# A change to a kernel

A Trainium2 kernel in raw Bass. Each change is traced through the code before it is run; then its result is given, and at the end why.

## The inputs

From the reference program:

~~~python
D_MODEL = 1024
BATCH = 1
SEQ = 512
DEPTH = 2
GRID_W = 64
CTX_LEN = 256
NA_HEAD_DIM = 64
NA_HEADS = (D_MODEL // 2) // NA_HEAD_DIM
NA_WIDTH = NA_HEADS * NA_HEAD_DIM
NA_WIN_H = 8
NA_WIN_W = 16
NA_QBLK_W = 16
NA_KBLK_W = 32
RET_HEAD_DIM = 128
RET_HEADS = (D_MODEL // 2) // RET_HEAD_DIM
RET_WIDTH = RET_HEADS * RET_HEAD_DIM
RET_CHUNK = 128
MIX_WIDTH = NA_WIDTH + RET_WIDTH
IN_COLS = 3 * NA_WIDTH + 5 * RET_WIDTH
ROPE_BASE = 10000.0
N_EXPERTS = 32
N_GROUPS = 8
EXPERTS_PER_GROUP = N_EXPERTS // N_GROUPS
TOP_K = 2
D_FF_EXPERT = D_MODEL // 2
MOE_BLOCK = 128
NORM_EPS = 1e-6
NEG_INF = -1e30
kernel_name = 'hybrid_na_retention_moe_dit'
_drawn_inputs = setup_inputs
def setup_inputs(seed: int = 0) -> dict:
    key = jax.random.key(seed)
    ks = jax.random.split(key, 20)
    f32 = jnp.float32
    nrm = lambda k, shape, s: jax.random.normal(k, shape, f32) * s
    base_decay = np.log(-np.log(1.0 - 2.0 ** (-5.0 - np.arange(RET_HEADS)))).astype(np.float32)
    return {
        'x': nrm(ks[0], (BATCH, SEQ, D_MODEL), 1.0),
        'c': nrm(ks[1], (BATCH, D_MODEL), 1.0),
        'ctx': nrm(ks[2], (BATCH, CTX_LEN, D_MODEL), 1.0),
        'c_ctx': nrm(ks[3], (D_MODEL,), 1.0),
        'ada_w': nrm(ks[4], (DEPTH, D_MODEL, 6 * D_MODEL), 0.5 * D_MODEL ** -0.5),
        'ada_b': nrm(ks[5], (DEPTH, 6 * D_MODEL), 0.02),
        'norm_mix_w': 1.0 + nrm(ks[6], (DEPTH, D_MODEL), 0.02),
        'norm_ffn_w': 1.0 + nrm(ks[7], (DEPTH, D_MODEL), 0.02),
        'w_in': nrm(ks[8], (DEPTH, D_MODEL, IN_COLS), D_MODEL ** -0.5),
        'na_q_norm': 1.0 + nrm(ks[9], (DEPTH, NA_HEAD_DIM), 0.02),
        'na_k_norm': 1.0 + nrm(ks[10], (DEPTH, NA_HEAD_DIM), 0.02),
        'na_rpb': nrm(ks[11], (DEPTH, NA_HEADS, 2 * NA_WIN_H - 1, 2 * NA_WIN_W - 1), 0.02),
        'ret_decay': jnp.asarray(base_decay)[None, None, :] + nrm(ks[12], (DEPTH, 2, RET_HEADS), 0.05),
        'w_out': nrm(ks[13], (DEPTH, MIX_WIDTH, D_MODEL), MIX_WIDTH ** -0.5),
        'router_w': nrm(ks[14], (D_MODEL, N_EXPERTS), D_MODEL ** -0.5),
        'router_bias': nrm(ks[15], (N_EXPERTS,), 0.01),
        'exp_w_gate': nrm(ks[16], (DEPTH, N_EXPERTS, D_MODEL, D_FF_EXPERT), D_MODEL ** -0.5),
        'exp_w_up': nrm(ks[17], (DEPTH, N_EXPERTS, D_MODEL, D_FF_EXPERT), D_MODEL ** -0.5),
        'exp_w_down': nrm(ks[18], (DEPTH, N_EXPERTS, D_FF_EXPERT, D_MODEL), D_FF_EXPERT ** -0.5),
    }
def setup_inputs(seed=0):
    import zlib
    import numpy as np
    out = dict(_drawn_inputs(seed))
    spreads = {}
    factors = {'na_q_norm': 8.0, 'na_k_norm': 8.0, 'na_rpb': 21.483}
    for name, (base, spread) in spreads.items():
        noise = np.random.default_rng([zlib.crc32(name.encode()), seed]).standard_normal(out[name].shape)
        drawn = base * np.exp(spread * noise) if base else spread * noise
        out[name] = __import__('jax').numpy.asarray(drawn.astype(out[name].dtype))
    for name, factor in factors.items():
        out[name] = (out[name] * factor).astype(out[name].dtype)
    return out
~~~

## The kernel

This version passes the check below. Parts that the changes do not touch are left out, as marked.

~~~python
from contextlib import ExitStack
import math
import numpy as np
import concourse.bass as bass
from concourse import mybir
F32 = mybir.dt.float32
F32R = mybir.dt.float32r
I32 = mybir.dt.int32
ACT = mybir.ActivationFunctionType
ALU = mybir.AluOpType
AX = mybir.AxisListType
P = 128
DEPTH, D, SEQ, CTX = 2, 1024, 512, 256
ROWS, COLS = 8, 64
KD = D // P
LAT = SEQ // P
NT = (SEQ + CTX) // P
TOK = SEQ + CTX
NAH, NAD = 8, 64
RH, RD = 4, 128
CH = 512
WIN_W, KBLK, QBLK = 16, 32, 16
KSPAN = KBLK * ROWS
NE, NG, EPG = 32, 8, 4
FF = 512
NOV = 2 * TOK // P + 2
NBLK = NE + NOV
UNITS = 12
NO_ROW = 4095
BIG = 1.0e30
EPS = 1e-6
RET_EPS = 1e-5
K = 256
HC = 256
N_STEPS = 32
PIECES_AT = 10
TURNS_AT = 6
QA, KA, VA = 48 * K, 60 * K, 72 * K
QB, KB, VB, GF = 84 * K, 96 * K, 108 * K, 120 * K
ARENA = 134 * K
SMALL = 444
KSTART = [0, 8, 24, 32]
BIAS_TYPE = [0, 1, 1, 2]
BIAS_START = [0, -8, -16]
V_TILES = [[0, 1], [6, 7], [7, 8], [2, 3]]
V_PAD = 16
S_BANKS = [0, 1, 2, 7]
OUT_BANKS = [0, 1, 6, 7]
def counted(units, pred):
    n, out = 0, []
    for u in units:
        n += bool(pred(u))
        out.append(n)
    return out
def build(nc, A):
    stack = ExitStack()
    with stack:
        def sb(name, shape, dt=F32):
            return stack.enter_context(nc.sbuf_tensor(name, shape, dt))
        def sem(name):
            return stack.enter_context(nc.semaphore(name))
        def dram(name, shape, dt=F32):
            return nc.dram_tensor(name, shape, dt).ap()
        X = sb("X", [P, NT, D])
# ... lines 65 to 80 left out
        PS = [stack.enter_context(nc.psum_tensor(f"PS{i}", [P, 512], F32)) for i in range(8)]
        used = [0]
        def cut(n):
            used[0] += n
            return small[:, used[0] - n:used[0]]
# ... lines 86 to 110 left out
        def area(off, shape):
            n = int(np.prod(shape))
            names = "abc"[:len(shape)]
            v = arena[:, off:off + n]
            if len(shape) > 1:
                pat = f"p ({' '.join(names)}) -> p {' '.join(names)}"
                v = v.rearrange(pat, **{names[i]: shape[i] for i in range(len(shape))})
            return v
        def split(name, at, shape):
            return nc.alloc_sbuf_tensor_at(name, [P] + shape, F32R, offset=at)
# ... lines 121 to 171 left out
        def raw(s, u):
            if u < 8:
                return (wg, wu)[u // 4][s][:, 2 * (u % 4):2 * (u % 4) + 2, :]
            return wd[s][:, u - 8, :].rearrange("p (a b) -> p a b", a=2)
# ... lines 176 to 191 left out
        def rt(shape):
            n = int(np.prod(shape))
            i, o = divmod(r_at[0], D)
            if o + n > D:
                i, o = i + 1, 0
            r_at[0] = i * D + o + n
            v = bc[i][:, o:o + n]
            if len(shape) > 1:
                names = "abc"[:len(shape)]
                v = v.rearrange(f"p ({' '.join(names)}) -> p {' '.join(names)}",
                                **{names[k]: shape[k] for k in range(len(shape))})
            return v
# ... lines 204 to 230 left out
        N_CONST = 11
        NAMES = """ada_in0 ada_in1 ada_done rows_in mod_rows mod_out
# ... lines 233 to 243 left out
        KEPT = ("xg_in0", "xg_in1", "y_out", "gb_in", "next_in", "y_in0", "y_in1", "y_in2", "y_in3", "y_in4",
                "y_in5", "z_first", "z_gated", "comb_done")
        SEMS = {(None, n): sem(n) for n in NAMES if n not in KEPT}
# ... lines 247 to 249 left out
        def S(l, name):
            return SEMS[l if name in KEPT else None, name]
        steps = {"dve": 0, "act": 0, "pool": 0, "pe": 0}
        meetings = {}
        def chain(eng, which, s):
            def link(ins):
                ins.then_inc(s, 1)
                steps[which] += 1
                eng.wait_ge(s, steps[which])
            return link
        def meet(eng, who):
            meetings[who] = meetings.get(who, 0) + 1
            eng.drain().then_inc(met, 1)
            eng.wait_ge(met, 5 * meetings[who])
        def tiles(l):
            return NT if l < DEPTH - 1 else LAT
        KIND = ["norm", "norm", "v", "rope", "rope", "v", "gate", "gate"]
        def proj_pairs(l, c):
            return 3 if l < DEPTH - 1 or c in (1, 2, 4, 5) else 2
        def proj_slots(l):
            return [(w, p) for p in range(proj_pairs(l, 0)) for w in range(3)] \
                + [(w, p) for w in range(3, N_STEPS) for p in range(proj_pairs(l, w // 4))]
        def step_end(l, w):
            return max(s for s, x in enumerate(proj_slots(l)) if x[0] == w)
        def step_start(l, w):
            return min(s for s, x in enumerate(proj_slots(l)) if x[0] == w)
        def split_at(l):
            return {step_end(l, w - 3) + 2: w for w in range(3, N_STEPS)}
        def turns_at(l):
            with_row = [n for n, u in enumerate(proj_units(l)) if needs_row(u)]
            return {max(proj_units(l)[n][3] + 2, TURNS_AT + m): n for m, n in enumerate(with_row)}
        def proj_units(l):
            return [(w // 4, p, w // 2 % 2, s) for s, (w, p) in enumerate(proj_slots(l)) if w % 2]
        def unit_at(l):
            return {u[3]: n for n, u in enumerate(proj_units(l))}
        def proj_bank(u):
            return PS[3 * u[2] + u[1]]
        def last_in_bank(l, w, p):
            return max([n for n, u in enumerate(proj_units(l)) if u[1] == p and u[2] == w // 2 % 2
                        and 4 * u[0] + 2 * u[2] + 1 < w], default=None)
        def needs_row(u):
            return KIND[u[0]] in ("norm", "rope")
        def act_reads(u):
            return KIND[u[0]] in ("norm", "v", "gate")
        def dve_reads(u):
            return KIND[u[0]] == "gate"
        def ada_pieces(l):
            own = [(l, r, k) for r in range(0 if l == 0 else 1, 3) for k in range(KD)]
            return own + ([(l + 1, 0, k) for k in range(KD)] if l < DEPTH - 1 else [])
        def ada_start(l):
            return KD if l == 0 else 0
        def after_slot(l, s):
            p = (s - PIECES_AT) // 2 + ada_start(l)
            return p if s >= PIECES_AT and s % 2 == 0 and p < len(ada_pieces(l)) else None
        def piece_slot(l, p):
            return PIECES_AT + 2 * (p - ada_start(l))
        def na_units(l):
            out = []
            for hp in range(NAH // 2):
                for j in range(LAT):
                    for e in range(2):
                        out.append((hp, j, e, [(KSTART[j] * ROWS, KSPAN), (SEQ, CTX)], V_TILES[j] + [4, 5],
                                    BIAS_TYPE[j]))
                if l < DEPTH - 1:
                    for t in (4, 5):
                        for e in range(2):
                            out.append((hp, t, e, [(SEQ, CTX)], [4, 5], None))
            return out
        def na_outputs(l):
            nu = na_units(l)
            out = []
            for hp in range(NAH // 2):
                for t0, n in ((0, LAT),) + (((LAT, 2),) if l < DEPTH - 1 else ()):
                    out.append((hp, t0, n, max(i for i, u in enumerate(nu) if u[0] == hp and t0 <= u[1] < t0 + n)))
            return out
        def v_rows(vt):
            return va[:, vt, :] if vt < NT else va_shift[:, vt - NT, :]
        def na_bank(l, n):
            return [i for i, x in enumerate(na_outputs(l)) if n <= x[3]][0]
        def ret_groups(l):
            out = []
            for r in range(RH):
                out.append((r, True, range(0, LAT), range(0, NT)))
                if l < DEPTH - 1:
                    out.append((r, False, range(LAT, NT), range(LAT, NT)))
            return out
        def ret_bank(g, d):
            return PS[2 + 2 * (g % 3) + d]
        def ret_steps(l):
            return [(g, a, r, qts, kt, a == len(kts) - 1)
                    for g, (r, _, qts, kts) in enumerate(ret_groups(l)) for a, kt in enumerate(kts)]
        def ret_end(l, g):
            return [m for m, x in enumerate(ret_steps(l)) if x[0] == g][-1] + 1
        def last_groups(l):
            return 2 if l < DEPTH - 1 else 1
        def normed(group, d):
            r, _, qts, _ = group
            n = len(qts)
            at = (slice(None), slice(qts[0], qts[0] + n), slice(r * RD, (r + 1) * RD))
            return ofb[d][:, 0:n * P].rearrange("p (a b) -> p a b", a=n), (gf, gb)[d][at], mix[at]
        block = stack.enter_context(nc.Block())
        @block.sync
        def _(sp):
            def const(dst, src):
                sp.dma_start(dst, src).then_inc(const_in, 16)
            def piece(l, p):
                ll, r, k = ada_pieces(l)[p]
                if p >= 2:
                    sp.wait_ge(S(l, "ada_done"), p - 1)
                if p % 2 and p in (ada_start(l), ada_start(l) + 1) and p >= ada_start(l):
                    sp.wait_ge(S(l, "hrow_ready"), NT)
                sp.dma_start(ada_w[p % 2], A["ada_w"][ll][k * P:(k + 1) * P, 2048 * r:2048 * (r + 1)]
                             .rearrange("p (j x) -> p j x", x=CH)).then_inc(S(l, f"ada_in{p % 2}"), 16)
            def store_rows(l, q):
                ll, r, _ = ada_pieces(l)[q * KD]
                sp.wait_ge(S(l, "mod_rows"), q + 1)
                sp.dma_start(mod_d[ll][r], rows[:, q % 3, :]).then_inc(S(l, "mod_out"), 16)
            def load_mod(l, dst, i, q):
                src = mod_d[l][q // 2].rearrange("(j s) x -> s j x", s=32)[i, 2 * (q % 2):2 * (q % 2) + 2, :]
                return sp.dma_start(dst.rearrange("p (a b) -> p a b", a=2), src.partition_broadcast(P))
# ... lines 370 to 373 left out
            def load_x(tiles_, ready):
                for t in tiles_:
                    src = A["x"][t * P:(t + 1) * P, :] if t < LAT else A["ctx"][(t - LAT) * P:(t - LAT + 1) * P, :]
                    sp.dma_start(X[:, t, :], src).then_inc(ready, 16)
            store_rows(0, 0)
# ... lines 379 to 397 left out
            def load_w(l, w):
                sp.dma_start(wc[w % 3], A["w_in"][l, w]).then_inc(S(l, f"wc_in{w % 3}"), 16)
            for l in range(DEPTH):
# ... lines 401 to 411 left out
                if l:
                    sp.wait_ge(S(l - 1, "comb_done"), tiles(l - 1))
                first = 3 * l + (0 if l == 0 else 1)
                for q in range(q0, n_parts):
                    sp.dma_start(rows[:, q % 3, :], A["ada_b"][first + q]).then_inc(S(l, "rows_in"), 16)
# ... lines 417 to 458 left out
                def expert_gate(s, e):
                    sp.dma_start(wg[s], A["exp_w_gate"][l, e].rearrange("(k p) n -> p k n", p=P))\
                        .then_inc(S(l, f"wg_in{s}"), 16)
                def expert_up(s, e):
                    sp.dma_start(wu[s], A["exp_w_up"][l, e].rearrange("(k p) n -> p k n", p=P))\
                        .then_inc(S(l, f"wu_in{s}"), 16)
                def expert_down(s, e):
                    sp.dma_start(wd[s], A["exp_w_down"][l, e].rearrange("(k p) n -> p k n", p=P))\
                        .then_inc(S(l, f"wd_in{s}"), 16)
# ... lines 468 to 511 left out
        def _(pool):
# ... lines 513 to 516 left out
            for l in range(DEPTH):
                def shift_row(t):
                    pool.wait_ge(S(l, "hrow_scaled"), t + 1)
                    pool.tensor_tensor(hrow1[t % 2], hrow1[t % 2], bc[1 if t < LAT else 3][:, :], ALU.add)\
                        .then_inc(S(l, "hrow_ready"), 1)
                for t in range(NT):
# ... lines 523 to 541 left out
                def mask_bias(what, heads):
                    pool.wait_ge(S(l, what), 16 * len(heads))
                    for h in heads:
                        pool.tensor_tensor(bias[h], bias[h], mask, ALU.add).then_inc(S(l, "bias_ready"), 1)
# ... lines 546 to 582 left out
                def gather(s, column, cp_count):
                    pool.tensor_copy(idx_slot[s][:, :], token[:, column]).then_inc(S(l, f"idx_cp{s}"), 1)
                    pool.wait_ge(S(l, f"idx_cp{s}"), cp_count)
                    pool.sem_inc(pool_passed, 1)
                    pool.indirect_dma_start(xg[s], None, h_d, bass.IndirectOffsetOnAxis(ap=idx_slot[s][:, :], axis=0),
                                            bounds_check=TOK - 1, oob_is_err=False)\
                        .then_inc(S(l, f"xg_in{s}"), 16)
# ... lines 590 to 594 left out
                def store(column, s, count):
                    pool.tensor_copy(y_idx[s], y_place[:, column]).then_inc(S(l, "y_idx_cp"), 1)
                    pool.wait_ge(S(l, "y_idx_cp"), count)
                    pool.sem_inc(pool_passed, 1)
                    pool.indirect_dma_start(y_d, bass.IndirectOffsetOnAxis(ap=y_idx[s], axis=0), yb[s], None,
                                            bounds_check=2 * TOK - 1, oob_is_err=False)\
                        .then_inc(S(l, "y_out"), 16)
                def store_last(b, s):
                    pool.wait_ge(S(l, "y_out"), 16 * b + 16)
                    pool.sem_inc(S(l, "yb_free"), 1)
                    pool.wait_ge(S(l, "y_copied"), 2 * b + 2)
                    store(bass.ds(b, 1), s, b + 2)
# ... lines 607 to 624 left out
        def _(pe):
            for l in range(DEPTH):
                def ada_piece(p):
                    ll, r, k = ada_pieces(l)[p]
                    q = p // KD
                    if k == 0 and q >= 1:
                        pe.wait_ge(S(l, "mod_rows"), q)
                    pe.wait_ge(S(l, f"ada_in{p % 2}"), 16 * (p // 2 + 1))
                    for j in range(4):
                        mm = pe.matmul(PS[7][32 * j:32 * j + 32, :], sc32[:, k, :], ada_w[p % 2][:, j, :],
                                       start=(k == 0), stop=(k == KD - 1), skip_group_check=True)
                    mm.then_inc(S(l, "ada_done"), 1)
# ... lines 637 to 642 left out
                def rows_to_T(t, row, banks, done, evacs):
                    for half in range(2):
                        u = 2 * t + half
                        if u >= len(banks):
                            for evac in evacs:
                                pe.wait_ge(evac, u - len(banks) + 1)
                        for i in range(4):
                            c = (half * 4 + i) * P
                            mm = pe.transpose(PS[banks[u % len(banks)]][:, i * P:(i + 1) * P], row[:, c:c + P],
                                              ident[:, :])
                        mm.then_inc(done, 1)
                def turn_h(t):
                    pe.wait_ge(S(l, "hrow_ready"), t + 1)
                    rows_to_T(t, hrow1[t % 2], [6, 7], S(l, "tr_done"), [S(l, "hT_ready"), S(l, "hlo_ready")])
                units, slots, at, turns, splits = proj_units(l), proj_slots(l), unit_at(l), turns_at(l), split_at(l)
                n_act, n_dve, n_row = (counted(units, f) for f in (act_reads, dve_reads, needs_row))
                def turn(n):
                    m = n_row[n] - 1
                    pe.wait_ge(S(l, "row_ready"), m + 1)
                    if m >= 1:
                        pe.wait_ge(S(l, "trow_evac"), m)
                    for i in range(4):
                        f, tile = divmod(i, 2)
                        o = tile * HC + f * P
                        mm = pe.transpose(PS[6][:, i * P:(i + 1) * P], rowbuf[m % 2][:, o:o + P], ident[:, :])
                    mm.then_inc(S(l, "trow_done"), 1)
                turn_h(0)
                turn_h(1)
                for s, (w, p) in enumerate(slots):
# ... lines 672 to 674 left out
                    if w == 0:
                        pe.wait_ge(S(l, "hT_ready"), 4 * p + 4)
                        pe.wait_ge(S(l, "hlo_ready"), 4 * p + 4)
                    before = last_in_bank(l, w, p) if w % 2 == 0 else None
                    if before is not None:
                        if n_act[before]:
# ... lines 681 to 719 left out
                def turn_p(n):
                    tiles_ = nu[n][4]
                    pe.wait_ge(S(l, "diag_ready"), n + 1)
                    if n >= 2:
                        pe.wait_ge(S(l, "pt_evac"), n - 1)
                    for i in range(len(tiles_)):
                        mm = pe.matmul(PS[3 + n % 2][:, i * P:(i + 1) * P], pexp[n % 2][:, i * P:(i + 1) * P],
                                       diag[n % 2], start=True, stop=True)
                    mm.then_inc(S(l, "pt_done"), 1)
# ... lines 729 to 750 left out
                def ret_scores(m):
                    g, a, r, qts, kt, _ = steps_r[m]
                    w = len(qts) * P
                    if m >= 2:
                        pe.wait_ge(S(l, "w_mult"), 2 * (m - 1))
                    pe.matmul(PS[m % 2][:, 0:w], kbT[:, r, kt * P:(kt + 1) * P],
                              qbT[:, r, qts[0] * P:qts[0] * P + w], start=True, stop=True)\
                        .then_inc(S(l, "st_done"), 1)
# ... lines 759 to 772 left out
                def router(t):
                    pe.wait_ge(S(l, "g_row"), t + 1)
                    rows_to_T(t, hrow2[t], [2, 3], S(l, "g_tr"), [S(l, "g_hT")])
                    pe.wait_ge(S(l, "g_hT"), 2 * t + 2)
                    for k in range(KD):
                        mm = pe.matmul(PS[4][:, t * NE:(t + 1) * NE], hT2[:, k, t * P:(t + 1) * P], rw[:, k, :],
                                       start=(k == 0), stop=(k == KD - 1))
                    mm.then_inc(S(l, "logit_done"), 1)
                def project_out(c, t, ks):
                    for k in ks:
                        mm = pe.matmul(PS[OUT_BANKS[(c * nt + t) % 4]][:, :],
                                       (mixT_na, mixT)[k // 4][:, k % 4, t * P:(t + 1) * P], (wo0, wo1)[c][:, k, :],
                                       start=(k == 0), stop=(k == KD - 1))
                    return mm
# ... lines 787 to 798 left out
                for c in range(2):
                    if c == 1:
                        pe.wait_ge(S(l, "wo_in1"), 16)
                    for t in range(nt):
# ... lines 803 to 805 left out
                        if n >= 4:
                            pe.wait_ge(S(l, "x_upd"), n - 3)
                        project_out(c, t, range(4 if n < LAT else 0, KD)).then_inc(S(l, "op_done"), 1)
                        if c == 1 and t >= 2:
                            router(t - 2)
# ... lines 811 to 824 left out
                pe.wait_ge(S(l, "route_ready"), 1)
                def turn_x(s, half):
                    for i in range(4):
                        c = (half * 4 + i) * P
                        mm = pe.transpose(PS[half][:, i * P:(i + 1) * P], xg[s][:, c:c + P], ident[:, :])
                    return mm
                def unit(b, u, hi, lo, banks, start, stop):
                    pe.wait_ge(S(l, "whi_ready"), b * UNITS + u + 1)
                    products = [(hi, w_hi), (lo, w_hi), (hi, w_lo)]
                    if u >= 8:
                        products = [(hi, w_hi), (hi, w_lo), (lo, w_hi)]
                    for i, (x, w) in enumerate(products):
                        if w is w_lo:
                            pe.wait_ge(S(l, "wlo_ready"), b * UNITS + u + 1)
                        if u == 8 and i == 2:
                            pe.wait_ge(S(l, "alo_ready"), b + 1)
                        for k in range(2):
                            one = banks[0] is banks[1]
                            mm = pe.matmul(banks[k][:, :], x[k], w[u % 3][:, k, :],
                                           start=start and i == 0 and (k == 0 or not one),
                                           stop=stop and i == 2 and (k == 1 or not one))
                    mm.then_inc(S(l, "w_used"), 1)
                pe.wait_ge(S(l, "xg_in0"), 16)
                turn_x(0, 0).then_inc(S(l, "xt_done"), 1)
                turn_x(0, 1).then_inc(S(l, "xg_used0"), 1)
                n_pairs = pe.value_load(ints[0:1, 79:80], min_val=NE // 2, max_val=NBLK // 2 - 1)
                with pe.Fori(0, n_pairs) as i:
                    for s in range(2):
                        o = 1 - s
                        b = 2 * i + s
                        pe.wait_ge(S(l, "xhi_ready"), 2 * b + 2)
                        pe.wait_ge(S(l, "xlo_ready"), 2 * b + 2)
                        for u in range(8):
                            bank = PS[2 + u // 4]
                            k = 2 * (u % 4)
                            unit(b, u, [x_hi[:, k + q, :] for q in range(2)], [x_lo[:, k + q, :] for q in range(2)],
                                 [bank, bank], u % 4 == 0, u % 4 == 3)
                        pe.wait_ge(S(l, f"xg_in{o}"), 16 * i + 16 + 16 * s)
                        turn_x(o, 0).then_inc(S(l, "xt_done"), 1)
                        pe.wait_ge(S(l, "a_ready"), b + 1)
                        for f in range(4):
                            mm = pe.transpose(PS[4][:, f * P:(f + 1) * P], act[:, f * P:(f + 1) * P], ident[:, :])
                        mm.then_inc(S(l, "at_done"), 1)
                        turn_x(o, 1).then_inc(S(l, f"xg_used{o}"), 1)
                        pe.wait_ge(S(l, "ahi_ready"), b + 1)
                        pe.wait_ge(S(l, "y_copied"), 2 * b + 2)
                        for f in range(4):
                            unit(b, 8 + f, [a_hi[:, f, :]] * 2, [a_lo[:, f, :]] * 2, [PS[5], PS[6]], f == 0, f == 3)
                meet(pe, "pe")
                if l < DEPTH - 1:
                    pe.wait_ge(cleared, 1)
                    pe.drain()
        @block.scalar
        def _(act_e):
            link = chain(act_e, "act", act_step)
            act_e.wait_ge(cc_in, 16)
            act_e.activation(cth, cc, ACT.Tanh, scale=0.5).then_inc(sc_tanh, 1)
            def evac_h(l, t):
                for half in range(2):
                    u = 2 * t + half
                    act_e.wait_ge(S(l, "tr_done"), u + 1)
                    act_e.activation(h_hi[:, 4 * half:4 * half + 4, t * P:(t + 1) * P],
                                     PS[6 + half][:, :].rearrange("p (a b) -> p a b", a=4), ACT.Copy)\
                        .then_inc(S(l, "hT_ready"), 1)
            def high_w(l, w):
                act_e.wait_ge(S(l, f"wc_in{w % 3}"), 16 * (w // 3 + 1))
                act_e.activation(wc_hi[w % 3][:, :, :], wc[w % 3], ACT.Copy).then_inc(S(l, "wch_ready"), 1)
            def front(l, t):
                if t >= 1:
                    squares(l, t - 1)
                if t == 2:
                    high_w(l, 0)
                    high_w(l, 1)
                if t == 3:
                    high_w(l, 2)
                if t >= 3:
                    evac_h(l, t - 3)
            def squares(l, t):
                if l == 0 and t % 2 == 0:
                    act_e.wait_ge((x_in0, x_in1, x_in2)[t // 2], 32)
                if t >= 2:
                    act_e.wait_ge(S(l, "ss_done"), t - 1)
                act_e.activation(junk[t % 2], X[:, t, :], ACT.Square, accum_out=ss[:, t:t + 1])\
                    .then_inc(S(l, "ss_done"), 1)
            for l in range(DEPTH):
                if l == 0:
                    for t in range(NT + 1):
                        front(0, t)
                    act_e.wait_ge(const_in, 16 * N_CONST)
                    act_e.activation(decay, decay, ACT.Exp).then_inc(decay_exp, 1)
                units, slots, at, turns, splits = proj_units(l), proj_slots(l), unit_at(l), turns_at(l), split_at(l)
                n_row = counted(units, needs_row)
                n_norm = counted(units, lambda u: KIND[u[0]] == "norm")
                def evac_row(n):
                    c, p, half, _ = units[n]
                    m = n_row[n] - 1
                    dst = {0: qaT, 1: kaT, 3: qbT, 4: kbT}[c]
                    act_e.wait_ge(S(l, "trow_done"), m + 1)
                    act_e.activation(dst[:, 2 * half:2 * half + 2, 2 * p * P:(2 * p + 2) * P],
                                     PS[6][:, :].rearrange("p (a b) -> p a b", a=2), ACT.Copy)\
                        .then_inc(S(l, "trow_evac"), 1)
                for s in range(len(slots) + 2):
                    if s in at:
                        n = at[s]
                        c, p, half, _ = units[n]
                        kind = KIND[c]
                        bank = proj_bank(units[n])
                        two = bank[:, :].rearrange("p (a b) -> p a b", a=2)
                        cols = slice(half * HC, (half + 1) * HC)
                        if kind == "gate" and KIND[units[n - 1][0]] != "gate":
                            act_e.wait_ge(S(l, "ada_done"), len(ada_pieces(l)))
                            act_e.wait_ge(S(l, "mod_out"), 16 * (len(ada_pieces(l)) // KD))
                        if act_reads(units[n]):
                            act_e.wait_ge(S(l, "slot_done"), s + 1)
                        if kind == "norm":
                            m = n_norm[n] - 1
                            if m >= 2:
                                act_e.wait_ge(S(l, "qk_ms_ready"), m - 1)
                            act_e.activation(sqbuf[m % 2], bank[:, :], ACT.Square).then_inc(S(l, "act_rel"), 1)
                        elif kind == "v":
                            act_e.activation({2: va, 5: vb}[c][:, 2 * p:2 * p + 2, cols], two, ACT.Copy)\
                                .then_inc(S(l, "act_rel"), 1)
                        elif kind == "gate":
                            act_e.activation({6: gf, 7: gb}[c][:, 2 * p:2 * p + 2, cols], two, ACT.Tanh, scale=0.5)\
                                .then_inc(S(l, "act_rel"), 1)
                    if s in turns:
                        evac_row(turns[s])
                    if s in (3, 4):
                        evac_h(l, s + 1)
                    if s in splits:
                        act_e.wait_ge(S(l, "slot_done"), s - 1)
                        high_w(l, splits[s])
                meet(act_e, "act_e")
                nu = na_units(l)
                def evac_p(n):
                    w = len(nu[n][4])
                    act_e.wait_ge(S(l, "pt_done"), n + 1)
                    if n >= 2:
                        act_e.wait_ge(S(l, "pv_done"), n // 2)
                    act_e.activation(pT[n % 2][:, 0:w, :],
                                     PS[3 + n % 2][:, 0:w * P].rearrange("p (a b) -> p a b", a=w), ACT.Copy)\
                        .then_inc(S(l, "pt_evac"), 1)
                for n in range(len(nu) + 6):
                    if 2 <= n < len(nu) + 2:
                        evac_p(n - 2)
                    if n < len(nu):
                        hp, j, e, ranges, _, _ = nu[n]
                        w = sum(k for _, k in ranges)
                        act_e.wait_ge(S(l, "nm_ready"), n + 1)
                        if n >= 2:
                            act_e.wait_ge(S(l, "pt_done"), n - 1)
                        act_e.activation(pexp[n % 2][:, 0:w], PS[S_BANKS[n % 4]][:, 0:w], ACT.Exp,
# ... lines 977 to 986 left out
                for m, (g, a, r, qts, _, _) in enumerate(ret_steps(l)):
# ... lines 988 to 990 left out
                    for d in range(2):
                        if m >= 2:
                            act_e.wait_ge(S(l, "w_mult"), 2 * m + d - 3)
                        src = delta[a // 3][:, a % 3, d, :] if qts[0] == 0 else dctx[:, d, a, :]
                        lg = decay[:, (l * 2 + d) * RH + r:(l * 2 + d) * RH + r + 1]
                        act_e.activation(dec[(2 * m + d) % 4][:, 0:w], src, ACT.Exp, bias=lnscale, scale=lg)\
# ... lines 997 to 1022 left out
                def evac_x(half):
                    act_e.activation(x_hi[:, 4 * half:4 * half + 4, :],
                                     PS[half][:, :].rearrange("p (a b) -> p a b", a=4), ACT.Copy)\
                        .then_inc(S(l, "xhi_ready"), 1)
# ... lines 1027 to 1030 left out
                def evac_y(b, s):
                    act_e.wait_ge(S(l, "yb_free"), b + 1)
                    for c in range(2):
                        act_e.activation(yb[s][:, c * CH:(c + 1) * CH], PS[5 + c][:, :], ACT.Copy)\
                            .then_inc(S(l, "y_copied"), 1)
# ... lines 1036 to 1041 left out
                        def high(u):
                            if u % 4 == 0:
                                act_e.wait_ge(S(l, ("wg_in", "wu_in", "wd_in")[u // 4] + str(s)), 16 * i + 16)
                            act_e.wait_ge(S(l, "w_used"), b * UNITS + u + 1)
                            act_e.activation(w_hi[u % 3][:, :, :], raw(s, u), ACT.Copy).then_inc(S(l, "whi_ready"), 1)
# ... lines 1047 to 1080 left out
        def _(dve):
            link = chain(dve, "dve", dve_step)
            def route(l):
                T = tiles(l)
                v = {}
                for n, a in route_t.items():
                    per = {NT: T, NT + 1: T + 1, 2 * NT: 2 * T, NT * NG: T * NG}.get(a.shape[1], a.shape[1])
                    v[n] = a[:, 0:per, :] if len(a.shape) == 3 else a[:, 0:per]
                def tt(out, a, b, op):
                    link(dve.tensor_tensor(out, a, b, op))
                def ts(out, a, x, op, y=None, op2=None):
                    link(dve.tensor_scalar(out, a, x, y, op, op2) if op2 is not None
                         else dve.tensor_scalar(out, a, x, None, op))
                def red(out, a, op):
                    link(dve.tensor_reduce(out, a, AX.X, op))
                def over(a, n):
                    return a.unsqueeze(2).broadcast_to([P, a.shape[1], n])
                def per_token(a, n, times=T):
                    return a.unsqueeze(1).broadcast_to([P, times, n])
                def two(a):
                    return a.unsqueeze(1).broadcast_to([P, 2, T, NE])
                def kte(a):
                    return a.rearrange("p (k t) e -> p k t e", k=2)
# ... lines 1104 to 1133 left out
                    i = dve.tensor_tensor(v["before"][:, t + 1, :], v["before"][:, t, :], v["M"][:, t, :], ALU.add)
# ... lines 1135 to 1160 left out
                tt(qcmp, over(v["full"], T - 1), per_token(ovidx[:, 1:T], T - 1, 2 * T), ALU.is_ge)
                red(v["q"], qcmp, ALU.add)
                link(dve.scalar_tensor_tensor(v["r"], v["q"], -float(P), v["rank"], ALU.mult, ALU.add))
                ts(v["pos"], v["q"], 0.0, ALU.is_gt)
                link(dve.scalar_tensor_tensor(v["blk"], v["ov"], float(NE - 1), v["q"], ALU.add, ALU.add))
                tt(v["blk"], v["blk"], v["e"], ALU.subtract)
                tt(v["blk"], v["blk"], v["pos"], ALU.mult)
                tt(v["blk"], v["blk"], v["e"], ALU.add)
                dve.wait_ge(S(l, "numbers_in"), 16)
                tt(v["in_blk"], over(v["blk"], NBLK), per_token(blk_no, NBLK, 2 * T), ALU.is_equal)
                numbers = less_none.rearrange("p (k t) -> p k t", k=2)[:, :, 0:T].unsqueeze(3)\
                    .broadcast_to([P, 2, T, NBLK])
                tt(kte(v["in_blk"]), kte(v["in_blk"]), numbers, ALU.mult)
                dve.tensor_tensor(in_row[:, 0:2 * T, :], over(v["r"], P), per_token(row_no, P, 2 * T), ALU.is_equal)\
                    .then_inc(S(l, "places_ready"), 1)
                tt(v["ovcmp"], v["ovinc"].unsqueeze(1).broadcast_to([P, NOV, NE]),
                   ovidx.unsqueeze(2).broadcast_to([P, NOV, NE]), ALU.is_le)
                red(v["ovexp"], v["ovcmp"], ALU.add)
                dve.wait_ge(S(l, "places_done"), 1)
                ts(assign, PS[0][:, 0:NBLK], float(NO_ROW), ALU.add)
                ts(second, assign, float(TOK), ALU.is_ge)
                dve.scalar_tensor_tensor(token, second, -float(TOK), assign, ALU.mult, ALU.add)\
                    .then_inc(S(l, "token_ready"), 1)
                link(dve.memset(y_place[:, 0:1], NO_ROW))
                link(dve.tensor_copy(y_place[:, 1:NBLK + 1], assign))
                ts(ints[:, NE:NBLK], v["ovexp"], float(NE - 1), ALU.min)
                nov = v["ovinc"][:, NE - 1:NE]
                ts(v["npair"], nov, 0.0, ALU.is_gt, float(NE // 2), ALU.add)
                for m in range(1, NOV // 2 - 1):
                    link(dve.scalar_tensor_tensor(v["npair"], nov, 2.0 * m, v["npair"], ALU.is_gt, ALU.add))
                dve.tensor_copy(ints[:, 79:80], v["npair"]).then_inc(S(l, "route_ready"), 1)
            dve.wait_ge(cc_in, 16)
            link(dve.memset(sc32[:, :, :], 0.0))
            dve.wait_ge(sc_tanh, 1)
            link(dve.scalar_tensor_tensor(cth, cth, 1.0, cc, ALU.add, ALU.mult))
            dve.tensor_scalar(sc32[:, :, 0:2], cth.rearrange("p (k i) -> p k i", i=2), 0.5, None, ALU.mult)\
                .then_inc(sc_ready, 1)
            dve.wait_ge(S(0, "rows_in"), 16)
            dve.wait_ge(S(0, "ada_done"), KD)
            dve.tensor_tensor(rows[:, 0, :], PS[7][:, :], rows[:, 0, :], ALU.add).then_inc(S(0, "mod_rows"), 1)
            def scale_norm_weight(streams):
                for i in streams:
                    n = 2 * i
                    link(dve.scalar_tensor_tensor(bc[n][:, :], bc[n][:, :], 1.0, normw, ALU.add, ALU.mult))
            def mean_square(l, t):
                dve.wait_ge(S(l, "ss_done"), t + 1)
                dve.tensor_scalar(msq[:, t:t + 1], ss[:, t:t + 1], 1.0 / D, EPS, ALU.mult, ALU.add)\
                    .then_inc(S(l, "ms_ready"), 1)
            def mixer_row(l, t):
                dve.wait_ge(S(l, "rstd_ready"), t + 1)
                if t >= 2:
                    dve.wait_ge(S(l, "tr_done"), 2 * (t - 1))
                dve.scalar_tensor_tensor(hrow1[t % 2], X[:, t, :], rstd[:, t:t + 1], bc[0 if t < LAT else 2][:, :],
                                         ALU.mult, ALU.mult).then_inc(S(l, "hrow_scaled"), 1)
            def low_h(l, t):
                for half in range(2):
                    o = (slice(None), slice(4 * half, 4 * half + 4), slice(t * P, (t + 1) * P))
                    dve.wait_ge(S(l, "hT_ready"), 2 * t + half + 1)
                    dve.tensor_tensor(h_lo[o], PS[6 + half][:, :].rearrange("p (a b) -> p a b", a=4),
                                      h_hi[o].bitcast(F32), ALU.subtract).then_inc(S(l, "hlo_ready"), 1)
            def low_wc(l, w):
                dve.wait_ge(S(l, "wch_ready"), w + 1)
                dve.tensor_tensor(wc_lo[w % 3][:, :, :], wc[w % 3], wc_hi[w % 3][:, :, :].bitcast(F32), ALU.subtract)\
                    .then_inc(S(l, "wcl_ready"), 1)
            def front(l, t):
                if l and t >= 1:
                    mean_square(l, t - 1)
                if l and t in (2, 3, 4):
                    low_wc(l, t - 2)
                if t >= 1:
                    mixer_row(l, t - 1)
                if l == 0:
                    mean_square(l, t)
                    if t in (2, 3, 4):
                        low_wc(l, t - 2)
                if t in (2, 3):
                    low_h(l, t - 2)
            def front_end(l):
                if l:
                    mean_square(l, NT - 1)
                low_h(l, 2)
                mixer_row(l, NT - 1)
            for l in range(DEPTH):
                if l == 0:
                    dve.wait_ge(S(l, "modb_in"), 48)
                    scale_norm_weight((0,))
                    for t in range(NT):
                        if t == LAT:
                            dve.wait_ge(S(l, "modc_in"), 32)
                            scale_norm_weight((1,))
                        front(l, t)
                    front_end(l)
                units, slots, at, turns, splits = proj_units(l), proj_slots(l), unit_at(l), turns_at(l), split_at(l)
                n_act, n_row = counted(units, act_reads), counted(units, needs_row)
                n_norm = counted(units, lambda u: KIND[u[0]] == "norm")
                def row_free(n):
                    m = n_row[n] - 1
                    if m >= 2:
                        dve.wait_ge(S(l, "trow_done"), m - 1)
                    return rowbuf[m % 2]
                def norm_front(n):
                    b = (n_norm[n] - 1) % 2
                    o = slice(b * NAH, (b + 1) * NAH)
                    dve.wait_ge(S(l, "act_rel"), n_act[n])
                    link(dve.tensor_reduce(qk_ss[:, o], sqbuf[b].rearrange("p (h d) -> p h d", h=NAH), AX.X, ALU.add))
                    dve.tensor_scalar(qk_ms[:, o], qk_ss[:, o], 1.0 / NAD, EPS, ALU.mult, ALU.add)\
                        .then_inc(S(l, "qk_ms_ready"), 1)
                def norm_back(n):
                    c = units[n][0]
                    b = (n_norm[n] - 1) % 2
                    row = row_free(n).rearrange("p (h d) -> p h d", h=NAH)
                    dve.wait_ge(S(l, "qk_rs_ready"), n_norm[n])
                    link(dve.tensor_tensor(row, proj_bank(units[n])[:, :].rearrange("p (h d) -> p h d", h=NAH),
                                           qk_rs[:, b * NAH:(b + 1) * NAH].unsqueeze(2)
                                           .broadcast_to([P, NAH, NAD]), ALU.mult))
                    dve.tensor_tensor(row, row, nag[:, 2 * c + l:2 * c + l + 1, :].broadcast_to([P, NAH, NAD]),
                                      ALU.mult).then_inc(S(l, "row_ready"), 1)
                def rope(n):
                    _, p, _, slot = units[n]
                    t = 2 * p
                    row = row_free(n)
                    bank = proj_bank(units[n])
                    dve.wait_ge(S(l, "slot_done"), slot + 1)
                    if t >= LAT:
                        dve.tensor_copy(row, bank[:, :]).then_inc(S(l, "row_ready"), 1)
                        return
                    v = bank[:, :].rearrange("p (t h a b) -> p t h a b", t=2, h=2, a=4)
                    q = sqbuf[n % 2].rearrange("p (t h a b) -> p t h a b", t=2, h=2, a=4)
                    link(dve.tensor_tensor(row.rearrange("p (t h d) -> p t h d", t=2, h=2),
                                           bank[:, :].rearrange("p (t h d) -> p t h d", t=2, h=2),
                                           cosF[:, t:t + 2, :].unsqueeze(2).broadcast_to([P, 2, 2, RD]), ALU.mult))
                    sn = sinF[:, t:t + 2, :].rearrange("p t (a b) -> p t a b", a=2)
                    for ax in range(2):
                        s2 = sn[:, :, ax:ax + 1, :].broadcast_to([P, 2, 2, 32])
                        link(dve.tensor_tensor(q[:, :, :, 2 * ax, :], v[:, :, :, 2 * ax + 1, :], s2, ALU.mult))
                        link(dve.tensor_tensor(q[:, :, :, 2 * ax + 1, :], v[:, :, :, 2 * ax, :], s2, ALU.mult))
                    for x in (0, 1):
                        i = dve.tensor_tensor(
                            row.rearrange("p (g b) -> p g b", b=32)[:, x::2, :],
                            row.rearrange("p (g b) -> p g b", b=32)[:, x::2, :],
                            sqbuf[n % 2].rearrange("p (g b) -> p g b", b=32)[:, x::2, :],
                            ALU.subtract if x == 0 else ALU.add)
                        if x == 0:
                            link(i)
                    i.then_inc(S(l, "row_ready"), 1)
                if l == 0:
                    dve.wait_ge(const_in, 16 * N_CONST)
                    dve.wait_ge(decay_exp, 1)
                    dve.tensor_scalar(decay, decay, -1.0, None, ALU.mult).then_inc(lg_ready, 1)
                    link(dve.tensor_scalar(nag[:, 0:2, :], nag[:, 0:2, :], NAD ** -0.5, None, ALU.mult))
                dve.wait_ge(S(l, "tab_in"), 32)
                q0 = ada_start(l) // KD
                n_parts = len(ada_pieces(l)) // KD
                for s in range(len(slots) + 1):
                    for q in range(q0, n_parts):
                        if s == piece_slot(l, (q + 1) * KD - 1) + 1:
                            dve.wait_ge(S(l, "rows_in"), 16 * n_parts)
                            dve.wait_ge(S(l, "ada_done"), (q + 1) * KD)
                            dve.tensor_tensor(rows[:, q % 3, :], PS[7][:, :], rows[:, q % 3, :], ALU.add)\
                                .then_inc(S(l, "mod_rows"), 1)
                    kind = KIND[units[at[s]][0]] if s in at else None
                    if kind == "norm":
                        norm_front(at[s])
# ... lines 1324 to 1334 left out
                    if s in (1, 3, 4):
                        low_h(l, {1: 3, 3: 4, 4: 5}[s])
                    if s in splits:
                        low_wc(l, splits[s])
# ... lines 1339 to 1344 left out
                def inverse_sum(n):
                    dve.wait_ge(S(l, "p_ready"), n + 1)
                    link(dve.reciprocal(rinv[:, n:n + 1], rsum[:, n:n + 1]))
                    if n >= 2:
                        dve.wait_ge(S(l, "pt_done"), n - 1)
                    dve.tensor_scalar(diag[n % 2], ident[:, :], rinv[:, n:n + 1], None, ALU.mult)\
                        .then_inc(S(l, "diag_ready"), 1)
# ... lines 1352 to 1369 left out
                def head_norm(g, part):
# ... lines 1371 to 1379 left out
                    if part < 2:
# ... lines 1381 to 1385 left out
                        link(ins)
                    else:
                        if d == 0 and g:
                            dve.wait_ge(S(l, "ret_norm"), g)
# ... lines 1390 to 1403 left out
                for m, (g, a, r, qts, kt, _) in enumerate(ret_steps(l)):
# ... lines 1405 to 1413 left out
                    first = g - g % behind
                    slot = a if g == first else NT + a
                    if behind == 1:
                        slot = a - 1
# ... lines 1418 to 1427 left out
                def ffn_row(t):
                    a, b = (0, 1) if t < LAT else (2, 3)
                    dve.wait_ge(S(l, "g_rs"), t + 1)
                    link(dve.scalar_tensor_tensor(hrow2[t], X[:, t, :], rstd[:, t:t + 1], bc[a][:, :],
                                                  ALU.mult, ALU.mult))
                    dve.tensor_tensor(hrow2[t], hrow2[t], bc[b][:, :], ALU.add).then_inc(S(l, "g_row"), 1)
                for n in range(2 * nt):
                    c, t = divmod(n, nt)
                    dve.wait_ge(S(l, "op_done"), n + 1)
                    link(dve.tensor_tensor(otmp[n % 2], PS[OUT_BANKS[n % 4]][:, :],
                                           mix_gate[0 if t < LAT else 1][:, c * CH:(c + 1) * CH], ALU.mult))
                    xs = X[:, t, c * CH:(c + 1) * CH]
                    dve.tensor_tensor(xs, xs, otmp[n % 2], ALU.add).then_inc(S(l, "x_upd"), 1)
# ... lines 1441 to 1450 left out
                def low(dst, src, hi, ready):
                    dve.tensor_tensor(dst, src, hi.bitcast(F32), ALU.subtract).then_inc(S(l, ready), 1)
                def low_x(half):
                    o = slice(4 * half, 4 * half + 4)
                    low(x_lo[:, o, :], PS[half][:, :].rearrange("p (a b) -> p a b", a=4), x_hi[:, o, :], "xlo_ready")
# ... lines 1456 to 1461 left out
                        def low_w(u):
                            dve.wait_ge(S(l, "whi_ready"), b * UNITS + u + 1)
                            low(w_lo[u % 3][:, :, :], raw(s, u), w_hi[u % 3][:, :, :], "wlo_ready")
# ... lines 1465 to 1490 left out
                for t in range(nt):
                    v = y1[t]
                    dve.wait_ge(S(l, "z_first"), t + 1)
                    link(dve.scalar_tensor_tensor(v, y2[t], wgt[:, 2 * t + 1:2 * t + 2], v, ALU.mult, ALU.add))
                    dve.tensor_tensor(v, v, ffn_gate[0 if t < LAT else 1], ALU.mult).then_inc(S(l, "z_gated"), 1)
                    if l < DEPTH - 1:
                        front(l + 1, t)
                    else:
                        dve.wait_ge(S(l, "z_gated"), t + 1)
                        dve.tensor_tensor(X[:, t, :], X[:, t, :], v, ALU.add).then_inc(S(l, "comb_done"), 1)
# ... lines 1501 to 1535 left out
def kernel(**inputs):
# ... lines 1537 to 1559 left out
    aps = {n: nc.dram_tensor(f"in_{n}", a.shape, mybir.dt.from_np(a.dtype), kind="ExternalInput").ap()
           for n, a in arrays.items()}
    aps["out"] = nc.dram_tensor("out_x", (SEQ, D), F32, kind="ExternalOutput").ap()
# ... lines 1563 to 1567 left out
~~~

## The check

Each version is built for the chip and then run in the instruction-level simulator with its race detector on. The run must end, and the outputs must be finite and agree with the reference within bounds. A version can fail by a data race, a semaphore race, a deadlock, NaN or inf, wrong values, a read of memory that it has not written, or a refusal by the build. The simulator fills memory that was never written with NaN and refuses most reads of bytes that still belong to an earlier tile.

## Change 1, to the kernel above

~~~diff
--- before.py
+++ after.py
@@ -897,8 +897,9 @@
                     high_w(l, 1)
                 if t == 3:
                     high_w(l, 2)
-                if t >= 3:
-                    evac_h(l, t - 3)
+                ahead = 3 if l == 0 else 2
+                if 0 <= t - ahead <= NT - 3:
+                    evac_h(l, t - ahead)
             def squares(l, t):
                 if l == 0 and t % 2 == 0:
                     act_e.wait_ge((x_in0, x_in1, x_in2)[t // 2], 32)
@@ -1233,12 +1234,13 @@
                     mean_square(l, t)
                     if t in (2, 3, 4):
                         low_wc(l, t - 2)
-                if t in (2, 3):
+                if t in ((2, 3) if l == 0 else (2, 3, 4)):
                     low_h(l, t - 2)
             def front_end(l):
                 if l:
                     mean_square(l, NT - 1)
-                low_h(l, 2)
+                else:
+                    low_h(l, 2)
                 mixer_row(l, NT - 1)
             for l in range(DEPTH):
                 if l == 0:
~~~

### Trace

1. The hunks, in order.
 - ACT `front`: for `l == 0`, `ahead = 3`. Otherwise `ahead = 2`, with the guard `0 <= t - ahead <= NT - 3`. Touches `evac_h`: `h_hi`, PS[6]/PS[7], `tr_done`, `hT_ready`.
 - DVE `front`: `low_h` at t = 2, 3 for layer 0, and at 2, 3, 4 for layer 1. Touches `h_lo`, the same banks, `hlo_ready`.
 - DVE `front_end`: `low_h(l, 2)` only in layer 0.

2. Layer 0, ACT: `for t in range(NT + 1): front(0, t)` gives t = 0..6 with NT = 6. The old guard emitted tiles 0..3 at t = 3..6. The new one needs 0 <= t-3 <= 3, so the same four. DVE keeps (2, 3) and `low_h(l, 2)`. Layer 0 is unchanged.

3. Layer 1, counts. Tile 5's square comes from `squares(l, t - 1)` at t = 6, so ACT's unprinted calls must reach t = 6. Old evacuations were tiles 0..3 at t = 3..6; new are tiles 0..3 at t = 2..5. At t = 6, t-2 = 4 exceeds 3, so tile 4 is not duplicated, and `if s in (3, 4): evac_h(l, s + 1)` still supplies 4 and 5. DVE emits 0, 1, 2 at t = 2, 3, 4, then tile 3 at s = 1 and 4, 5 at s = 3, 4. Both semaphores still reach 12, in tile order.

4. First layer-1 trip: can ACT stop for ever at t = 2 in `evac_h(1, 0)`? It waits `tr_done` 1, hence `turn_h(0)`, `hrow_ready` 1, and `hrow_scaled` 1. `mixer_row(0)` is in DVE `front(1, 1)`, after `mean_square(0)`, whose `ss_done` 1 came from ACT `front(1, 1)`. `squares(1)` also precedes the evacuation in ACT `front(1, 2)`, so `mean_square(1)` can run too.

5. Could Pool hold `shift_row(0)` behind later work? Lines 523 to 541 are left out. The old DVE already blocked in `front(1, 2)` at `low_h(0)`, having issued only `mean_square(1)` and `mixer_row(1)`. So Pool's `shift_row(0)` cannot need tile 2's mean square. `z_gated` 3 may precede it, and that needs `z_first` 3. If ACT issues `z_first` for t before `front(l+1, t)`, this closes; those lines (1047 to 1080) are not printed, so this order remains a residual risk.

6. Middle trip, t = 4. ACT does `squares(3)`, then `evac_h(2)`, waiting `tr_done` 5 and 6. `turn_h(2)` needs `hrow_ready` 3, from `mixer_row(2)` in DVE `front(1, 3)`, and through `rows_to_T` needs counts 3 and 4 of `hT_ready` and `hlo_ready`. Those are tile 1: ACT t = 3, DVE t = 3. DVE t = 4 issues `low_wc(2)` and `mixer_row(3)` before the new `low_h(2)`. If PE projects slots 0..2 before that transpose, their weights come from `high_w` at ACT t = 2, 3 and `low_wc` at DVE t = 2, 3, 4, all earlier. Slot 0's two waits are for 4, tiles 0 and 1. No cycle.

7. Last trip, t = 5. `evac_h(3)` needs `turn_h(3)`: `hrow_ready` 4 from `mixer_row(3)` at DVE t = 4, and `hlo_ready` up to 6 from the moved `low_h(2)`, also DVE t = 4. `squares(4)` precedes the evacuation. At DVE t = 5, `mixer_row(4)` waits `tr_done` 6; in `front_end`, `mixer_row(5)` waits 8, supplied by `turn_h(3)`. The removed `low_h(2)` has already run.

8. PSUM: can ACT and DVE meet in bank 6? `low_h` waits `hT_ready` 2t+half+1 for the very half it reads, and the next transpose waits both evacuation counts. The Trainium skill's PSUM page makes two engines on one bank and quadrant an error; these completion semaphores exclude it here.

9. Memory: does an earlier write land on live data? `low_h(0)` already wrote its own columns of every k chunk of `h_lo` at DVE t = 2, before `y1[3..5]` were consumed, so moving tile 2 from `front_end` to t = 4 likely gains no overlap with those. For `h_hi`, tile 0 moves from ACT t = 3 to t = 2; it already preceded tile 4's and 5's consumption. An alias with tile 2's or 3's buffers would matter, but the allocation lines are left out, and no printed line shows one.

10. No new operand or name needs a legality check; the calls are the old ones moved. The riskiest access is ACT's `h_hi` write one trip earlier, ordered for its input by `act_e.wait_ge(S(l, "tr_done"), u + 1)`. The printed dependencies are acyclic and the counts agree, so the forecast is a pass, with unseen ACT ordering and `h_hi` placement as the doubt.

Verdict before the run: it passes the check (chance of passing: 80 in 100).

### Result

The version passed the check.

## Why change 1 passed

A near version deadlocked:

~~~text
DeadlockException: Deadlock detected!
simulate(): machine quiescent with 30 timeline(s) still parked — deadlock:
  core 0 I-10092: parked on SemWait { wait: SyncWait { sync_type: semaphore, id: 129, ant_name: Some("tr_done"), wait_mode: sem_ge_imm, wait_value: Some(7), wait_reg: None }, receive_overhead_ns: 8 }
  core 0 I-1024: parked on SemWait { wait: SyncWait { sync_type: semaphore, id: 125, ant_name: Some("ms_ready"), wait_mode: sem_ge_imm, wait_value: Some(6), wait_reg: None }, receive_overhead_ns: 35 }
[cut]
~~~

From that version to this one:

~~~diff
--- before.py
+++ after.py
@@ -1235,10 +1235,11 @@
                     if t in (2, 3, 4):
                         low_wc(l, t - 2)
-                if t in (2, 3):
+                if t in ((2, 3) if l == 0 else (2, 3, 4)):
                     low_h(l, t - 2)
             def front_end(l):
                 if l:
                     mean_square(l, NT - 1)
-                low_h(l, 2)
+                else:
+                    low_h(l, 2)
                 mixer_row(l, NT - 1)
             for l in range(DEPTH):
~~~

The easiest break was layer 1 at ACT trip t = 5, where `evac_h(1, 3)` now comes before `squares(1, 5)` (trip 6). `evac_h(1, 3)` first waits `tr_done` 7. PE's `turn_h(3)` supplies that count after `hT_ready` and `hlo_ready` reach 5, and the tile's second half needs 6. Counts 5 and 6 of `hlo_ready` come from `low_h(1, 2)`.

The line that keeps this right is `if t in ((2, 3) if l == 0 else (2, 3, 4)):`. It issues `low_h(1, 2)` at DVE t = 4, after `mean_square(1, 3)`, which needs `ss_done` 4 from ACT trip 4. Its own input, `hT_ready` 5 and 6, comes from `evac_h(1, 2)` in that same ACT trip. No wait points forward.

The near version left `low_h(l, 2)` in `front_end`, behind `mean_square(l, NT - 1)`. That call waits `ss_done` 6, from `squares(1, 5)`, queued on ACT behind `evac_h(1, 3)`. The cycle is ACT, PE, DVE, ACT.

The message fits: `tr_done` 7 is that evacuation's wait, and `ms_ready` 6 is what `mean_square(1, 5)` would have raised. The DVE and PE waits are not in the shown part, so those links come from the code and are likely. The deciding rule, also from the code, is that each engine meets its waits in program order.

The trace in hindsight. Step 7 decided it: `turn_h(3)` needs "`hlo_ready` up to 6 from the moved `low_h(2)`, also DVE t = 4". It did not spell out the alternative, in which `low_h(2)` sits behind `ss_done` 6, but its order closes that cycle.

Step 5 is false in "having issued only `mean_square(1)` and `mixer_row(1)`": `front(1, 2)` also issues `low_wc(0)`, and `front(1, 1)` had issued `mean_square(0)` and `mixer_row(0)`. Its conclusion stands.

Step 10 named the early `h_hi` write as riskiest; the near run points to the place of `low_h(2)`.

Steps 3, 5 and 9 leaned on left-out lines: the trip count, the `z_first` order, the buffer placement. The pass settles those doubts for the simulator; the chip is not run.

To carry over. When an evacuation moves ahead of other work on its engine, follow its wait through the transpose's release counts to the other reader of the bank, and check that this reader is not queued behind a wait on the work just overtaken.
